# A change to a kernel

A Trainium2 kernel in Tile. Each change is traced through the code before it is run; then its result is given, and at the end why.

## The inputs

From the reference program:

~~~python
D_MODEL = 1024
BATCH = 1
SEQ = 128
DEPTH = 1
DEC_BATCH = 1
DEC_SEQ = 512
PAST_LEN = 128
GRID_W = 64
HEAD_DIM = 64
ATTN_DIM = D_MODEL // 2
N_HEADS = ATTN_DIM // HEAD_DIM
N_KV = 2
KV_GROUP = N_HEADS // N_KV
KV_DIM = N_KV * HEAD_DIM
CONV_DIM = D_MODEL - ATTN_DIM
CONV_WIDTH = 3
D_FF = -(-(8 * D_MODEL) // (3 * 256)) * 256
IN_DIM = ATTN_DIM + 2 * KV_DIM + 3 * CONV_DIM
ROT_PAIRS = HEAD_DIM // 4
ROPE_THETA = 10000.0
Q_BLOCK = 128
RMS_EPS = 1e-6
kernel_name = "hymba_diffusion_prefix_step"
_drawn_inputs = setup_inputs
def setup_inputs(seed: int = 0) -> dict:
    key = jax.random.key(seed)
    ks = jax.random.split(key, 20)
    f = jnp.float32
    nrm = lambda k, shape, s: jax.random.normal(k, shape, f) * s
    return {
        "x_prompt": nrm(ks[0], (BATCH, SEQ, D_MODEL), 1.0),
        "x_sample": nrm(ks[1], (DEC_BATCH, DEC_SEQ, D_MODEL), 1.0),
        "c": nrm(ks[2], (DEC_BATCH, D_MODEL), 1.0),
        "cache_k": nrm(ks[3], (DEC_BATCH, DEPTH, PAST_LEN, N_KV, HEAD_DIM), 1.0),
        "cache_v": nrm(ks[4], (DEC_BATCH, DEPTH, PAST_LEN, N_KV, HEAD_DIM), 1.0),
        "c_ctx": nrm(ks[5], (D_MODEL,), 1.0),
        "norm_mix": 1.0 + nrm(ks[6], (DEPTH, D_MODEL), 0.02),
        "norm_ffn": 1.0 + nrm(ks[7], (DEPTH, D_MODEL), 0.02),
        "w_ada": nrm(ks[8], (DEPTH, D_MODEL, 6 * D_MODEL), 0.5 * D_MODEL ** -0.5),
        "b_ada": nrm(ks[9], (DEPTH, 6 * D_MODEL), 0.02),
        "w_in": nrm(ks[10], (DEPTH, D_MODEL, IN_DIM), D_MODEL ** -0.5),
        "q_norm": 1.0 + nrm(ks[11], (DEPTH, HEAD_DIM), 0.02),
        "k_norm": 1.0 + nrm(ks[12], (DEPTH, HEAD_DIM), 0.02),
        "conv_w": nrm(ks[13], (DEPTH, CONV_WIDTH, CONV_DIM), CONV_WIDTH ** -0.5),
        "attn_out_norm": 1.0 + nrm(ks[14], (DEPTH, ATTN_DIM), 0.02),
        "conv_out_norm": 1.0 + nrm(ks[15], (DEPTH, CONV_DIM), 0.02),
        "w_out": nrm(ks[16], (DEPTH, D_MODEL, D_MODEL), D_MODEL ** -0.5),
        "w_gate_up": nrm(ks[17], (DEPTH, D_MODEL, 2 * D_FF), D_MODEL ** -0.5),
        "w_down": nrm(ks[18], (DEPTH, D_FF, D_MODEL), D_FF ** -0.5),
    }
def setup_inputs(seed=0):
    import zlib
    import numpy as np
    out = dict(_drawn_inputs(seed))
    spreads = {}
    factors = {'norm_mix': 2.856,
     'norm_ffn': 8.0,
     'q_norm': 8.0,
     'k_norm': 3.159,
     'attn_out_norm': 8.0,
     'conv_out_norm': 8.0}
    for name, (base, spread) in spreads.items():
        noise = np.random.default_rng([zlib.crc32(name.encode()), seed]).standard_normal(out[name].shape)
        drawn = base * np.exp(spread * noise) if base else spread * noise
        out[name] = __import__('jax').numpy.asarray(drawn.astype(out[name].dtype))
    for name, factor in factors.items():
        out[name] = (out[name] * factor).astype(out[name].dtype)
    return out
~~~

## The kernel

This version passes the check below. Parts that the changes do not touch are left out, as marked.

~~~python
import itertools
from contextlib import ExitStack
import concourse.bass as bass
import concourse.tile as tile
from concourse import mybir
from concourse.masks import make_identity
from concourse._compat import with_exitstack
F32 = mybir.dt.float32
F32R = mybir.dt.float32r
AF = mybir.ActivationFunctionType
ALU = mybir.AluOpType
AX = mybir.AxisListType
P = 128
D = 1024
KD = D // P
NL = 4
NT = 5
TOK = NT * P
CTX = 4
HD = 64
NH = 8
NKV = 2
GRP = NH // NKV
DFF = 2816
NF = DFF // P
HALF = TOK // 2
NKEY = 640
EPS = 1e-6
CG = 32
SOQ = [0, -300, -300, -300]
P1SEQ = 'm h a 0 1 2 3 4'
P1PRE = ('r0 r1 r2 x0 r3 x1 v0 x2 a0 w0 x3 m0 r4 h00 a1 q02 q01 x4 q00 m1 h01 h10 a2 q03 h11 p0 q04 c0')
XB = 3
XTE = [0, 1, 0, 1, 1, 1, 0, 1, 1, 0]
SEQ = ('k1 c0 q4 k4 C0 k0 K4 Q4 q0 a0 k2 F1 a1 t0 K0 k3 K1 o0 t1 F1 Q0 K2 o1 K3 F1 S0.0 F1 F1 S0.1 F1 q1 '
       'F1 F1 S1.0 F1 T0.0 S1.1 T0.1 F1 T0.2 O0.0 O0.1 S2.0 O0.2 T1.0 F1 T1.1 O1.0 S2.1 T1.2 F1 Q1 F1 '
       'S3.0 F1 r4 O1.1 F1 O1.2 F1 T2.0 F1 T2.1 S3.1 T2.2 F1 q2 F1 O2.0 F1 O2.1 S4.0 O2.2 T3.0 F1 T3.1 '
       'F1 S4.1 O3.0 F1 T3.2 O3.1 F1 S5.0 F1 O3.2 T4.0 F1 T4.1 S5.1 F1 F1 T4.2 O4.0 O4.1 F1 S6.0 O4.2 '
       'T5.0 F1 T5.1 S6.1 F1 O5.0 F1 O5.1 r0 T5.2 F1 F1 Q2 S7.0 O5.2 q3 T6.0 F1 T6.1 F1 O6.0 T6.2 S7.1 '
       'F1 F1 O6.1 S8.0 O6.2 F1 T7.0 F1 F1 S8.1 T7.1 O7.0 F1 F1 T7.2 S9.0 F1 O7.1 F1 O7.2 T8.0 F1 T8.1 '
       'F1 S9.1 O8.0 F1 F1 O8.1 T8.2 F1 T9.0 S10.0 O8.2 F1 T9.1 O9.0 F1 Q3 S10.1 T9.2 O9.1 r1 F1 S11.0 '
       'F1 T10.0 O9.2 F1 F1 S11.1 T10.1 F1 F1 F1 O10.0 S12.0 T10.2 O10.1 T11.0 F1 O10.2 T11.1 F1 S12.1 '
       'T11.2 O11.0 O11.1 F1 O11.2 F1 F1 T12.0 S13.0 F1 T12.1 O12.0 S13.1 F1 T12.2 F1 O12.1 r2 S14.0 '
       'T13.0 F1 F1 O12.2 T13.1 S14.1 F1 F1 O13.0 T13.2 S15.0 O13.1 F1 T14.0 O13.2 S15.1 F1 F1 F1 T14.1 '
       'O14.0 F1 F1 F1 T15.0 O14.1 T14.2 F1 T15.1 F1 F1 F1 O14.2 F1 O15.0 T15.2 F1 O15.1 O15.2')
GB = 6
SOP = [20, 0]
CPP = 50
GSP = 30
GSN = -100
BSE = 60
AOP = 9
NPLAIN = 2
DLA = 5
DTM = 3
DSP = 0
RLA = 8
RLB = 13
G2S = (0, 3)
QEV = '00001'
PPO = ''
RSP = 0
CRP = '0e'
PX = 2
DSI = 0
PT = 2
PRB = 4
PHB = 2
XP = 50
XPL = 400
GSE = 0
TAT = (0, 1)
AWB = 4
AO = 6
SOON = 640
SOW = -850
NA = [0, 1]
QTB = 3
WFB = 3
WHB = 4
AHEAD = 3
OSQ = 2
AFB = 4
LOADS = [0, 0, 0, 0, 2, 1, -1, 0, 3, 3, 2, 2]
O_Q, O_K, O_GB, O_GC, O_U = 0, 512, 768, 1280, 1792
def build(ctx, tc, x_prompt, x_sample, c, cache_k, cache_v, c_ctx, norm_mix, norm_ffn, w_ada, b_ada,
          w_in, q_norm, k_norm, conv_w, attn_out_norm, conv_out_norm, w_out, w_gate_up, w_down,
          rope_c, rope_s, o_prompt, o_sample, o_k, o_v):
    nc = tc.nc
    act, dve, pool, pe, sp = nc.scalar, nc.vector, nc.gpsimd, nc.tensor, nc.sync
    pools = {}
    where = {}
    def open_pool(name, side, names):
        g = tc.tile_pool(name=name, bufs=1, side=side, reuse_waits="tile")
        pools[name] = (g, g.__enter__())
        for n in names.split():
            where[n] = name
    def open_psum(name, bufs):
        g = tc.tile_pool(name=name, bufs=1, space=bass.MemoryType.PSUM, reuse_waits="tile")
        pools["psum"] = (g, g.__enter__())
        pbufs.clear()
        pbufs.update(bufs)
    def close_pool(name):
        pools[name][0].__exit__(None, None, None)
# ... lines 105 to 107 left out
    def T(tag, shape, dt=F32, bufs=1):
        seq[0] += 1
        return pools[where.get(tag, "A")][1].tile(list(shape), dt, tag=tag, bufs=bufs, name=f"{tag}_{seq[0]}")
    def PB(shape=(P, 512), dt=F32, tag="t"):
        seq[0] += 1
        if kept.get(tag):
            w = kept[tag].pop()
            n = 1
            for y in shape[1:]:
                n *= y
            w = w[:, :n] if tag != "s" else w
            if tag != "s" and len(shape) > 2:
                names = "abc"[:len(shape) - 1]
                w = w.rearrange("p (" + " ".join(names) + ") -> p " + " ".join(names), **dict(zip(names, shape[1:])))
            return w
        return pools["psum"][1].tile(list(shape), dt, tag=tag, bufs=pbufs[tag], name=f"p{tag}_{seq[0]}")
    def PS2():
        return PB((P, 2, 512), tag="s")
    def T2(shape, dt=F32):
        return T("t2", shape, dt, 2)
    def f32(ap):
        return ap.bitcast(F32)
    def early(n):
        return tc.high_priority(n)
    def split(hi, lo, src):
        act.activation(hi, src, AF.Copy)
        dve.tensor_tensor(lo, src, f32(hi), ALU.subtract)
    def mm3(out, lh, ll, rh, rl, start, stop, more=False):
        pe.matmul(out, lh, rh, start=start, stop=False, skip_group_check=more)
        pe.matmul(out, lh, rl, start=False, stop=False, skip_group_check=more)
        pe.matmul(out, ll, rh, start=False, stop=stop, skip_group_check=more)
    def rstd_of(ss, n, scale, extra=None, tag="rs"):
        w = ss.shape[1]
        ms = T("ms", (P, w), F32, 4)
        dve.tensor_scalar(ms, ss, scale, EPS, ALU.mult, ALU.add)
        r = T(tag, (P, w), F32, 6)
        pool.tensor_tensor(r, ms, neghalf[:, :w], ALU.pow)
        if extra is not None:
            dve.tensor_scalar_mul(r, r, extra)
        return r
    open_pool("A", "left", "")
    open_pool("F", "right", "of y oz ysum m0 g1 rs5 cp")
    open_pool("H", "right", " ".join(f"hH{k} hL{k}" for k in range(KD)))
    open_pool("B1", "left", "t2 tab selT identr ck cv")
    open_pool("B0", "left", "crow rows rows2 res x xT hF af")
    open_psum("pp1", {"t": 2, "c": 2, "s": 2})
    x_dram = [x_sample[0, t * P:(t + 1) * P, :] for t in range(NL)] + [x_prompt[0]]
# ... lines 155 to 158 left out
    wg = w_gate_up[0].rearrange("(k p) n -> p k n", p=P)
    wd = w_down[0].rearrange("(k p) n -> p k n", p=P)
    order, place, stream_at, phase = [], {}, [0], [0]
    def plan(key, src, ph=0, ring="w", gain=None):
        place[key] = len(order)
        order.append([key, src, ph, ring, gain, None])
    ops = [0]
# ... lines 166 to 184 left out
    sums = {}
    def load(e, later=False):
        key, src, ph, ring, gain, _ = e
        if ring == "op":
# ... lines 189 to 191 left out
        wf = T("aw", (P, a, b), F32, AWB) if ring == "a" else T("wf", (P, a, b), F32, WFB)
# ... lines 193 to 201 left out
    in_pre = [False]
    def load_split(e, wf):
        key, src, ph, ring, gain, _ = e
        a, b = src.shape[1], src.shape[2]
        wh = T(ring + "h", (P, a, b), F32R, WHB)
        wl = T(ring + "l", (P, a, b), F32R, WHB)
# ... lines 208 to 215 left out
        e[5] = (wh, wl)
    def load_next(later=False):
        load(order[stream_at[0]], later)
        stream_at[0] += 1
    def W(key):
        p = place[key]
        while not in_pre[0] and stream_at[0] < len(order):
            nxt = order[stream_at[0]][0][0]
            ahead = AO if nxt == "o" else AOP if nxt in ("g", "u", "op") else AHEAD
            if stream_at[0] > p + ahead or order[stream_at[0]][2] > phase[0]:
                break
            load_next()
        assert order[p][5] is not None, key
        return order[p][5]
    V_MIX, V_FFN, V_AON, V_CON, V_CW = 48, 56, 64, 68, 72
    ADA = [(2, 0), (2, 1), (3, 0), (3, 1), (4, 0), (4, 1)]
    CONV = [(off, ct) for ct in range(4) for off in (O_GC, O_U, O_GB)]
# ... lines 233 to 244 left out
        for kp in range(4):
            plan(("o", j, kp), wo[:, 2 * kp:2 * kp + 2, j * 512:(j + 1) * 512], 2 * j, "w", V_AON + 2 * kp)
    PLAIN, PRODS = ("A11", "A12", "A21", "A22"), ("A11", "S1", "S2", "A12", "S3", "S4", "A22")
    def plan_raw(f, x, ph=3):
        col = f * P + (DFF if x == "u" else 0)
        plan((x, f), wg[:, :, col:col + P], ph, "f")
    def plan_ops(f, names, ph=3):
        for x in names:
            plan(("op", f, x), None, ph, "op")
# ... lines 254 to 261 left out
    def ada1_load(k):
        out = []
        for h in range(2):
            wf = T("af", (P, 4, 2, P), F32, AFB)
            for i, col in enumerate((D + k * P, k * P)):
                sp.dma_start(wf[:, :, i], wa[:, 4 * h:4 * h + 4, col:col + P])
            out.append(wf)
            yield
        ada1[k] = out
        yield
# ... lines 272 to 285 left out
    def x_load():
        xt = T("x", (P, D), F32, NT)
        sp.dma_start(xt, x_dram[len(xs)])
        xs.append(xt)
    def ada1_next(n):
        for _ in range(n):
            next(loads, None)
# ... lines 293 to 312 left out
    def cond_mm(out, k, w):
        g = k % 4
        pe.matmul(out[CG * g:CG * (g + 1)], cp[:, k], w, start=(k < 4), stop=(k >= KD - 4), skip_group_check=True)
    vec = T("vec", (P, 84))
    nb = T("nb", (P, 2, KD))
    def vec_do():
        vps = PB((P, 64))
        pe.transpose(vps, rows, ident[:64, :64])
        dve.tensor_copy(vec[:, 0:64], vps)
        for i, (bo, no) in enumerate(((8, V_MIX), (32, V_FFN))):
            dve.scalar_tensor_tensor(nb[:, i], vec[:, bo:bo + KD], 1.0, vec[:, no:no + KD], ALU.add, ALU.mult)
    modA = [T(f"modA{i}", (P, KD, 2)) for i in range(2)]
    modB = [T(f"modB{i}", (P, KD, 2)) for i in range(2)]
    def mod_evict(i, f0, n, ps_sc, ps_sh):
        no = (V_MIX, V_FFN)[i]
        bo = (0, 24)[i]
        if ps_sc is not None:
            tmp = T("modt", (P, n, 2), F32, 2)
            dve.tensor_tensor(tmp, ps_sc, vec[:, no + f0:no + f0 + n].unsqueeze(2).to_broadcast([P, n, 2]), ALU.mult)
            dve.tensor_tensor(modA[i][:, f0:f0 + n, :], tmp,
                              nb[:, i, f0:f0 + n].unsqueeze(2).to_broadcast([P, n, 2]), ALU.add)
        if ps_sh is not None:
            dve.tensor_tensor(modB[i][:, f0:f0 + n, :], ps_sh,
                              vec[:, bo + f0:bo + f0 + n].unsqueeze(2).to_broadcast([P, n, 2]), ALU.add)
    hH = [T(f"hH{k}", (P, TOK), F32R) for k in range(KD)]
    hL = [T(f"hL{k}", (P, TOK), F32R) for k in range(KD)]
    def ada1_mm(k):
        while k not in ada1:
            ada1_next(1)
        rp = PB((P, 256), tag="c")
        for h, wf in enumerate(ada1[k]):
            for i in range(4):
                cond_mm(rp, 4 * h + i, wf[:, i].rearrange("p a b -> p (a b)"))
        res = T("res", (P, 256), F32, 2)
        dve.tensor_copy(res, rp)
        ada1[k] = res
    def ada1_mod(k):
        res = ada1.pop(k)
        mp = PB((P, 2, 1, 2))
        for i in range(2):
            pe.matmul(mp[:, i, 0], res[:, i * P:(i + 1) * P], sel[:, 0:2], start=True, stop=True)
        mod_evict(0, k, 1, mp[:, 0], mp[:, 1])
# ... lines 355 to 358 left out
        def turn(k):
            pe.transpose(tps[k // 4][:, k % 4 * P:(k % 4 + 1) * P], xs[t][:, k * P:(k + 1) * P], ident)
# ... lines 361 to 388 left out
    def x_norm(t):
        junk = T2((P, D), mybir.dt.bfloat16)
        ss = T("ss", (P, 1), F32, 6)
        act.activation(junk, xs[t], AF.Square, accum_out=ss)
        r = rstd_of(ss, 1, 1.0 / D)
        dve.tensor_scalar_mul(xs[t], xs[t], r)
    identr = T("identr", (P, P), F32R)
    def late_consts(_):
        dve.tensor_copy(identr, ident)
        for cc in range(2):
            dve.tensor_tensor(selT[:, cc], sel[:, cc:cc + 1].to_broadcast([P, P]),
                              ident[:, 2:3].to_broadcast([P, P]), ALU.add)
    qacc = []
    def q_mm(k, t):
        if not qacc:
            qa, qb = PS2(), PS2()
            qacc.extend([qa[:, 0], qa[:, 1], qb[:, 0], qb[:, 1], PB(tag="c")])
        wh, wl = W(("q", k // 2))
        s = slice(t * P, (t + 1) * P)
        mm3(qacc[t], hH[k][:, s], hL[k][:, s], wh[:, k % 2], wl[:, k % 2], k == 0, k == KD - 1)
    def vec2_do():
        vps = PB((P, 20))
        pe.transpose(vps, rows2, ident[:20, :20])
        dve.tensor_copy(vec[:, 64:84], vps)
    gain_rows = {nm: T("gn" + nm, (P, HD)) for nm in "qk"}
    def rows2_load():
        for nm, g in (("q", q_norm), ("k", k_norm)):
            pool.dma_start(gain_rows[nm], g[0].partition_broadcast(P))
        pool.dma_start(rows2[0:4, :], attn_out_norm[0].rearrange("(r q) -> r q", q=P))
        pool.dma_start(rows2[4:8, :], conv_out_norm[0].rearrange("(r q) -> r q", q=P))
        pool.dma_start(rows2[8:20, :], conv_w[0].rearrange("w (r q) -> (w r) q", q=P))
# ... lines 420 to 507 left out
    KA = T("KA", (P, NKV, 768), F32R)
    KB = T("KB", (P, NKV, 768), F32R)
    VS = T("VS", (P, 6, NKV, 2, HD), F32R)
    def k_split(k3):
        st = T("osq", (P, 2, NKV, 2, HD), F32R, OSQ)
        act.activation(st[:, 0], k3.unsqueeze(2).to_broadcast([P, NKV, 2, HD]), AF.Copy)
        dve.tensor_tensor(st[:, 1], k3.unsqueeze(2).to_broadcast([P, NKV, 2, HD]), f32(st[:, 0]), ALU.subtract)
        return st
    def k_turn(st, kt):
        tp = PB((P, 2, NKV, P), F32R)
        for i in range(2):
            for v in range(NKV):
                pe.transpose(tp[:, i, v], st[:, i, v].rearrange("p a d -> p (a d)"), identr)
        ks = slice(kt * P, (kt + 1) * P)
        act.activation(KA[:, :, ks], f32(tp[:, 0]), AF.Copy)
        dve.tensor_copy(KB[:, :, ks], f32(tp[:, 1]))
    def v_store(v3, kt):
        split(VS[:, kt, :, 0, :], VS[:, kt, :, 1, :], v3)
# ... lines 526 to 540 left out
    def q_split(t):
        o3 = head_norm(qraw[t], NH, t, 0)
        st = T("qT", (P, NH, 2, HD), F32R, QTB)
        act.activation(st[:, :, 0], o3, AF.Copy)
        dve.tensor_tensor(st[:, :, 1], o3, f32(st[:, :, 0]), ALU.subtract)
        return st
    def q_turn(st):
        q = T("qT", (P, NH, P), F32R, QTB)
        for g in range(2):
            tp = PB((P, 4, P), F32R)
            for h in range(4):
                pe.transpose(tp[:, h], st[:, 4 * g + h].rearrange("p a d -> p (a d)"), identr)
            act.activation(q[:, 4 * g:4 * g + 4], f32(tp), AF.Copy)
        return q
    g1 = [T("g1", (P, D), F32, 2) for _ in range(2)]
    PADW = 644
    yf = T("y", (P, 4, PADW - 2))
    ysum = T("ysum", (P, PADW - 2))
    CH = [(0, 384), (384, 256)]
    PIECES = [(0, slice(0, 384), slice(0, 384), slice(1, 385)),
              (1, slice(0, 128), slice(384, 512), slice(385, 513)),
              (1, slice(128, 256), slice(512, 640), slice(515, 643))]
    def conv_mm(off, ct, out):
        wh, wl = W(("conv", off, ct))
        for c0, n in CH:
            acc = PB((P, 512), tag="c")[:, :n]
            for k in range(KD):
                pe.matmul(acc, wh[:, k], hH[k][:, c0:c0 + n], start=(k == 0), stop=False)
                pe.matmul(acc, wh[:, k], hL[k][:, c0:c0 + n], start=False, stop=False)
                pe.matmul(acc, wl[:, k], hH[k][:, c0:c0 + n], start=False, stop=(k == KD - 1))
                if k in (2, 5):
                    yield
            out.append(acc)
            yield
# ... lines 575 to 577 left out
        for i, _ in enumerate(conv_mm(O_GC, ct, gps)):
# ... lines 579 to 586 left out
        for i, _ in enumerate(conv_mm(O_U, ct, ups)):
# ... lines 588 to 597 left out
        for i, _ in enumerate(conv_mm(O_GB, ct, bps)):
# ... lines 599 to 641 left out
    def ada_some(n):
        for _ in range(n):
            if next(ada_gen, 0) is None:
                yield
    rB = [None] * NT
    def conv_rms():
        sps = PB((P, NT), tag="c")
        for t in range(NT):
            c0 = t * P + (2 if t == CTX else 0)
            pe.matmul(sps[:, t:t + 1], ysum[:, c0:c0 + P], ones[:, 0:1], start=True, stop=True)
        r = rstd_of(sps, NT, 1.0 / 512, tag="rB")
        rB[:] = [r[:, t:t + 1] for t in range(NT)]
    filler = itertools.chain(*(conv_steps(ct) for ct in range(4)), ada_some(12))
    NFILL = 12 * 6 + 12
    used = [0]
    def F(n=1):
        for _ in range(n):
            if used[0] < NFILL:
                next(filler)
                used[0] += 1
    of = [None] * NT
# ... lines 663 to 689 left out
    GRPS = [(0, 1), (2, 3), (4,)]
    def att_t(u, g):
        kts = GRPS[g]
        n = len(kts)
        tp = PB((P, n, 2, P))
        for i, kt in enumerate(kts):
            for h in range(2):
                pe.transpose(tp[:, i, h], u[3][h][:, kt * P:(kt + 1) * P], ident)
        ph = T("ph", (P, 2, 2, P), F32R, PHB)[:, :n]
        pl = T("pl", (P, 2, 2, P), F32R, PHB)[:, :n]
        with early(SOON):
            split(ph, pl, tp)
        u[4].append((ph, pl))
# ... lines 703 to 708 left out
        last = g == len(GRPS) - 1
# ... lines 710 to 755 left out
    def ctx_t(v):
        tp = PB((P, GRP, P))
        for h in range(GRP):
            pe.transpose(tp[:, h], cu[v][:, h], ident)
        ph = T("ph", (P, GRP, P), F32R, PHB)
        pl = T("pl", (P, GRP, P), F32R, PHB)
        with early(SOON):
            split(ph, pl, tp)
        cu[v] = (ph, pl)
    def ctx_o(v):
        ov = PB((P, 2, 2, P), tag="o")
        w = VS[:, 0, v].rearrange("p a d -> p (a d)")
        for n, x in enumerate(cu[v]):
            pe.matmul(ov.rearrange("p a b q -> p (a b q)"), w, x.rearrange("p h q -> p (h q)"), start=(n == 0), stop=(n == 1))
        e = T2((P, 2, 2, P))
        act.activation(e, ov, AF.Copy)
        att_add(CTX, v, e)
    def att_rms(t):
        sps = PB((P, 1))
        for p in range(2):
            pe.matmul(sps, osq[t][:, p], ones[:, 0:1], start=(p == 0), stop=(p == 1))
        rA[t] = rstd_of(sps, 1, 1.0 / 512, tag="rA")
    def unit(t, v, p):
        return [t, v, p, [], [], None]
    units = [unit(t, v, p) for t in range(NL) for v in range(NKV) for p in range(2)]
    ks, qs = {}, {}
    def k_first():
        ks["c"] = k_split(ck)
        v_store(cv, 1)
    def rms_of(t):
        if t == CTX or t >= 0:
            att_rms(t)
# ... lines 788 to 804 left out
        for _ in range(1):
# ... lines 806 to 814 left out
    LO, HI = slice(0, HALF), slice(HALF, TOK)
    FPOS = [(t + 1) * P for t in range(NL)] + [0]
    x2 = [None] * NT
    x2n = {}
    TORD = [[CTX] + list(range(NL))] * 2
    def h2_turn(t):
        cc = 1 if t == CTX else 0
        for g in range(2):
            tp = PB((P, 4, P))
            for i in range(4):
                k = 4 * g + i
                pe.transpose(tp[:, i], x2n[t][:, k * P:(k + 1) * P], ident)
            for i in range(4):
                k = 4 * g + i
                with early(XPL):
                    act.activation(h2[g][:, i, FPOS[t]:FPOS[t] + P], tp[:, i], AF.Identity,
                                   bias=modB[1][:, k, cc:cc + 1], scale=modA[1][:, k, cc:cc + 1])
    def mix_half(src):
        mh = T("mH", (P, 4, P), F32R, 4)
        ml = T("mL", (P, 4, P), F32R, 4)
        split(mh, ml, src)
        return mh, ml
    g2 = [T("g2", (P, D), F32, 2) for _ in range(2)]
    B, Bsrc = {}, {}
    B, Bsrc = {}, {}
    def b_tile(name):
        w = T("gT", (P, 2, 4, HALF), F32R, 3) if name == "B12" else T(name, (P, 2, 4, HALF), F32R)
        Bsrc[name] = w
        B[name] = [(w[:, 0, i], w[:, 1, i]) for i in range(4)]
    def b_split(name, src, c0, c1):
        if name not in B:
            b_tile(name)
        w = Bsrc[name][:, :, :, c0:c1]
        with early(BSE):
            split(w[:, 0], w[:, 1], src)
    def b_lo(c0, c1):
        for x in range(2):
            b_split(f"B{x + 1}1", h2[x][:, :, c0:c1], c0, c1)
    def b_hi(c0, c1):
        for x in range(2):
            b_split(f"B{x + 1}2", h2[x][:, :, HALF + c0:HALF + c1], c0, c1)
    def b_sums():
        ta, tb = (T("cu", (P, 4, HALF), F32, 3) for _ in range(2))
        b11, b21, b12, b22 = (h2[x][:, :, y] for y in (LO, HI) for x in range(2))
        for name, out, x, y in (("T1", ta, b12, b11), ("T2", ta, b22, ta), ("T3", tb, b22, b12), ("T4", ta, b21, ta)):
            dve.tensor_tensor(out, x, y, ALU.subtract)
            b_split(name, out, 0, HALF)
    for j in range(2):
        cols = slice(j * 512, (j + 1) * 512)
# ... lines 864 to 910 left out
    st, pair, gdram, late = {}, [None, None], [], []
    gd_pool = tc.tile_pool(name="gd", bufs=1, space=bass.MemoryType.DRAM)
    gd = gd_pool.__enter__()
    def FB():
        return PB((P, 512), tag="f")
    def prod(out, f, a, b, start=True, stop=True, more=False):
        w = W(("op", f, a))
        for k in range(4):
            mm3(out[:, :HALF], w[:, 0, k], w[:, 1, k], *B[b][k], start and k == 0, stop and k == 3, more)
    def plain(f, bs, toks, between=None):
        ps = [FB(), FB()]
        for x, a in zip(ps, ("A1", "A2")):
            for i in (1, 2):
                prod(x, f, f"{a}{i}", bs[i - 1], i == 1, i == 2)
                if between and (a, i) == between[0]:
                    between[1]()
        if toks is LO:
# ... lines 928 to 934 left out
    def cu_of(f):
        if f % 2 == 0:
            pair[0] = T("cu", (P, 2, TOK), F32, 3)
        return pair[0][:, f % 2]
    def ff_out(f, cu):
        if f % 2 == 0:
            pair[1] = T("gT", (P, 2048), F32R, 3), cu
            g = pair[1][0][:, 0:768].rearrange("p (a t) -> p a t", a=2)
            src = cu[:, 0:384]
        else:
            g = pair[1][0][:, 768:2048].rearrange("p (a t) -> p a t", a=2)
            src = cu
        with early(GSP if f >= NPLAIN else GSN):
            split(g[:, 0], g[:, 1], src)
        if f % 2 == 0:
            return
        g, ca = pair[1]
        c_lo, c_hi = slice(P, 3 * P), slice(3 * P, TOK)
        s4, g4 = T("sg", (P, 4, 256)), T("gT", (P, 4, 2, 256), F32R, 3)
        with early(GSP if f >= NPLAIN else GSN):
            dve.tensor_tensor(s4[:, 0], ca[:, c_hi], cu[:, c_hi], ALU.add)
            dve.tensor_tensor(s4[:, 2], ca[:, c_lo], ca[:, c_hi], ALU.subtract)
            dve.tensor_tensor(s4[:, 1], s4[:, 0], ca[:, c_lo], ALU.subtract)
            dve.tensor_tensor(s4[:, 3], cu[:, c_lo], s4[:, 1], ALU.subtract)
            split(g4[:, :, 0], g4[:, :, 1], s4)
        d = gd.tile([P, 4096], F32, tag=f"gd{f // 2}", name=f"gd_{f // 2}")
        gdram.append(d)
        def store():
            sp.dma_start(d[:, 0:2048], f32(g))
            sp.dma_start(d[:, 2048:4096], f32(g4.rearrange("p a b t -> p (a b t)")))
        if f == NF - 1:
            late.append(store)
        else:
            store()
    def copy_of(tag, ps):
        x = T(tag, (P, HALF))
        with early(CPP):
            act.activation(x, ps[:, :HALF], AF.Copy)
        return x
    def preload(ps):
        x = FB()
        with early(CPP):
            act.activation(x[:, :HALF], ps[:, :HALF], AF.Copy)
        return x
    def ff_a(f):
        b1 = FB()
        prod(b1, f, "A11", "B11")
        st[f] = [b1, preload(b1), None, None, None]
    def ff_c(f):
        st[f][2] = FB()
        prod(st[f][2], f, "S1", "T1")
        st[f][4] = copy_of("p5", st[f][2])
    def ff_d(f):
        prod(st[f][0], f, "S2", "T2", start=False, more=True)
        st[f][3] = copy_of("u2", st[f][0])
    def ff_e(f):
        b1, b2, b3, u2, p5 = st[f]
        prod(b2, f, "A12", "B21", start=False, more=True)
        cg, cu = T("cg", (P, TOK), F32, 2), cu_of(f)
        act.activation(cg[:, LO], b2[:, :HALF], AF.Silu)
        prod(b1, f, "S3", "T3", start=False, more=True)
        b4 = preload(b1)
        dve.tensor_tensor(cu[:, HI], b1[:, :HALF], p5, ALU.add)
        prod(b3, f, "S4", "B22", start=False, more=True)
        prod(b4, f, "A22", "T4", start=False, more=True)
        dve.tensor_tensor(cu[:, LO], b4[:, :HALF], cg[:, LO], ALU.mult)
        st[f] = cg, cu, b3, u2
    def ff_end(f):
        cg, cu, b3, u2 = st.pop(f)
        dve.tensor_tensor(cg[:, HI], b3[:, :HALF], u2, ALU.add)
        act.activation(cg[:, HI], cg[:, HI], AF.Silu)
        dve.tensor_tensor(cu[:, HI], cu[:, HI], cg[:, HI], ALU.mult)
        ff_out(f, cu)
    for f in range(NF):
        if f == 0:
            plain(0, ("B11", "B21"), LO, (("A1", 2), lambda: h2_turn(TORD[1][-2])))
            b_hi(0, 192)
            phase[0] = 3
            plain(1, ("B11", "B21"), LO, (("A1", 1), lambda: h2_turn(TORD[1][-1])))
            b_hi(192, HALF)
            b_sums()
            for x in range(NPLAIN):
                plain(x, ("B12", "B22"), HI)
        elif f >= NPLAIN:
            ff_a(f)
            ff_c(f)
            if f - 1 in st:
                ff_end(f - 1)
            ff_d(f)
            ff_e(f)
    ff_end(NF - 1)
    for n in ("G", "Y2", "Y1", "GT"):
        close_pool(n)
    open_pool("DG", "left", "tt q dm bb pad")
    open_pool("DR", "left", "r11 r12 r22 r21")
    NPR = NF // 2
    LATE, RIGHT = slice(0, 512), slice(512, D)
    raws, tsum, asrc = {}, {}, [0]
    def raw(q, p):
        if (q, p) not in raws:
            f, c = 2 * p + int(q[0]) - 1, (int(q[1]) - 1) * 512
            raws[q, p] = T("r" + q, (P, 512), F32, NPR)
            sp.dma_start(raws[q, p], wd[:, f, c:c + 512])
        return raws[q, p]
    def a_read(p, where_):
        tag = "wf" if asrc[0] % 5 < 3 else "sx"
        asrc[0] += 1
        d = gdram[p]
        if where_[0] == "S":
            i = int(where_[1]) - 1
            a = T(tag, (P, 2, 256), F32R, 3 if tag == "wf" else 2)
            sp.dma_start(f32(a), d[:, 2048 + 512 * i:2560 + 512 * i].rearrange("p (a t) -> p a t", a=2))
            return a
        base, w, c0, c1 = {"11": (0, 384, 0, 384), "1c": (0, 384, 0, 128), "12": (768, 640, 0, 384), "22": (768, 640, 384, 640)}[where_]
        a = T(tag, (P, 2, c1 - c0), F32R, 3 if tag == "wf" else 2)
        sp.dma_start(f32(a), d[:, base:base + 2 * w].rearrange("p (a t) -> p a t", a=2)[:, :, c0:c1])
        return a
    def sum_of(name, p):
        if name in ("T3", "T2"):
            if name == "T3":
                tsum[p] = T("tt", (P, 512), F32, NPR)
                dve.tensor_tensor(tsum[p], raw("22", p), raw("12", p), ALU.subtract)
            else:
                dve.tensor_tensor(tsum[p], tsum[p], raw("11", p), ALU.add)
            return tsum[p]
        x, y = (raw("12", p), raw("11", p)) if name == "T1" else (raw("21", p), tsum[p])
        dve.tensor_tensor(y, x, y, ALU.subtract)
        return y
    def b_op(name, p):
        src = raw(name[1:], p) if name[0] == "B" else sum_of(name, p)
        w = T(("wh", "wl")[ops[0] % 2], (P, 2, 512), F32R, WHB)
        ops[0] += 1
        split(w[:, 0], w[:, 1], src)
        return w
    sp_order = tc.manual_schedule(engines={mybir.EngineType.SP})
    sp_order.__enter__()
    STAGES = [("B11", "11"), ("B12", "1c"), ("T3", "S3"), ("B21", "12"), ("T2", "S2"), ("T1", "S1"), ("T4", "22"), ("B22", "S4")]
    dsteps = [(i, p) for i in range(len(STAGES)) for p in range(NPR)]
    made, gone = {}, [0]
    raw_order = [(x, p) for x in ("11", "12", "22", "21") for p in range(NPR)]
    def get(n):
        while raw_order and 4 * NPR - len(raw_order) < RLA + n * RLB // 10:
            raw(*raw_order.pop(0))
        for k in range(n, min(gone[0] + DLA, len(dsteps))):
            if k not in made:
                i, p = dsteps[k]
                with early(DSP):
                    a = a_read(p, STAGES[i][1])
                    c = None
                    if i == len(STAGES) - 1:
                        c = T("r11", (P, 2, P), F32R, NPR)
                        sp.dma_start(f32(c), gdram[p][:, 768:2048].rearrange("p (a t) -> p a t", a=2)[:, :, 0:P])
                    made[k] = a, b_op(STAGES[i][0], p), c
        if late:
            late.pop()()
        return made[n]
    def dmm(ps, l, r, first, last, c0=0, n=512):
        for a, (x, y) in enumerate(((0, 0), (0, 1), (1, 0))):
            for c in range(0, n, 256):
                pe.matmul(ps[:, c:c + 256], l[:, x], r[:, y, c0 + c:c0 + c + 256], start=first and a == 0 and c == 0,
                          stop=last and a == 2, skip_group_check=True)
    def g2_step(j, kp):
        w = T("x2n", (P, 2, 512), F32, 2)
        col = 5 * D + j * 512
        sp.dma_start(w, wa[:, 2 * kp:2 * kp + 2, col:col + 512])
        if kp == 0:
            g2acc[0] = T("bb", (P, 2, 512))
        for i in range(2):
            k = 2 * kp + i
            for cc in range(2):
                g = g2acc[0][:, cc]
                if k == 0:
                    dve.tensor_scalar_mul(g, w[:, i], cs[:, k, cc:cc + 1])
                else:
                    dve.scalar_tensor_tensor(g, w[:, i], cs[:, k, cc:cc + 1], g, ALU.mult, ALU.add)
    def g2_out(j):
        cols = slice(j * 512, (j + 1) * 512)
        bb = T("x2n", (P, 512), F32, 2)
        sp.dma_start(bb, b_ada[0, 5 * D + j * 512:5 * D + (j + 1) * 512].partition_broadcast(P))
        for cc in range(2):
            ps = PB()
            pe.matmul(ps, ones, g2acc[0][:, cc], start=True, stop=True)
            dve.tensor_tensor(g2[cc][:, cols], ps, bb, ALU.add)
    g2acc = [None]
    def settle(t, cols, ps, extra=None):
        n = cols.stop - cols.start
        cc = 1 if t == CTX else 0
        dm = T("dm", (P, 512), F32, 2)[:, :n]
        if extra is not None:
            dve.tensor_tensor(dm, ps, extra, ALU.add)
            ps = dm
        dve.tensor_tensor(dm, ps, g2[cc][:, cols], ALU.mult)
        dve.tensor_tensor(x2[t][:, cols], dm, x2[t][:, cols], ALU.add)
        sp.dma_start(o_dram[t][:, cols], x2[t][:, cols])
    X, Q, CX = [FB(), FB()], [FB(), FB()], [FB(), FB()]
    q7 = T("q", (P, 2, 512))
    def stage(i, jobs, end=None):
        cut = NPR - DTM
        for p in range(cut):
            a, b, c = get(i * NPR + p)
            for ps, fn, first, last, done in jobs:
                dmm(ps, fn(a, c), b, first and p == 0, False)
            gone[0] += 1
            if i in G2S and p % 2 == 0:
                g2_step(G2S.index(i), p // 2)
        if i in G2S:
            g2_out(G2S.index(i))
        tail = [get(i * NPR + p) for p in range(cut, NPR)]
        for n, (ps, fn, first, last, done) in enumerate(jobs):
            halves = ((0, 512),) if not (end and n == len(jobs) - 1) else ((0, 256), (256, 256))
            for c0, w in halves:
                for p, (a, b, c) in enumerate(tail):
                    dmm(ps[:, c0:], fn(a, c), b, False, last and p == DTM - 1, c0, w)
                if done:
                    done(c0, w)
        gone[0] += DTM
    def tok(n, base=0):
        return lambda a, c: a[:, :, base + n * P:base + (n + 1) * P]
    def copy(dst, src):
        with early(CPP):
            act.activation(dst, src, AF.Copy)
    def to(t, ps, col, extra=None):
        return lambda c0, w: settle(t, slice(col + c0, col + c0 + w), ps[:, c0:c0 + w], extra)
    stage(0, [(X[n], tok(n, P), True, True, None) for n in range(2)] + [(CX[0], tok(0), True, False, None)])
    stage(1, [(CX[1], tok(0), True, False, None)])
    stage(2, [(Q[n], tok(n), True, True, lambda c0, w, n=n: (copy(q7[:, n], Q[n]), copy(Q[n], X[n]))) for n in range(2)])
    stage(3, [(CX[0], tok(0), False, True, to(CTX, CX[0], 0))] + [(Q[n], tok(n, P), False, True, to(n, Q[n], 0)) for n in range(2)])
    stage(4, [(X[n], tok(n), False, True, lambda c0, w, n=n: copy(Q[n], X[n])) for n in range(2)])
    stage(5, [(Q[n], tok(n), False, True, to(2 + n, Q[n], 512, q7[:, n])) for n in range(2)])
    stage(6, [(X[n], tok(n), False, True, to(2 + n, X[n], 0, q7[:, n])) for n in range(2)])
    stage(7, [(CX[1], lambda a, c: c, False, True, to(CTX, CX[1], 512))] + [(Q[n], tok(n), False, True, to(n, Q[n], 512)) for n in range(2)], True)
    sp_order.__exit__(None, None, None)
    pe_order.__exit__(None, None, None)
    for n in ("psum", "DR", "DG", "X", "A"):
        close_pool(n)
    gd_pool.__exit__(None, None, None)
tile_hymba = with_exitstack(build)
_INS = ["x_prompt", "x_sample", "c", "cache_k", "cache_v", "c_ctx", "norm_mix", "norm_ffn", "w_ada", "b_ada",
        "w_in", "q_norm", "k_norm", "conv_w", "attn_out_norm", "conv_out_norm", "w_out", "w_gate_up", "w_down"]
_OUTS = [((1, 128, 1024), "float32"), ((1, 512, 1024), "float32"),
         ((1, 1, 128, 2, 64), "float32"), ((1, 1, 128, 2, 64), "float32")]
def _rope_constants():
    import numpy as np
    tok = np.arange(512)
    inv = (1.0 / (np.float32(10000.0) ** (np.arange(16, dtype=np.float32) / np.float32(16)))).astype(np.float32)
    cos = np.zeros((512, 2, 2, 16), np.float32)
    sin = np.zeros((512, 2, 2, 16), np.float32)
    for a, pos in enumerate((tok // 64, tok % 64)):
        ang = pos.astype(np.float32)[:, None] * inv
        cos[:, a, 0] = cos[:, a, 1] = np.cos(ang)
        sin[:, a, 0] = -np.sin(ang)
        sin[:, a, 1] = np.sin(ang)
    return cos.reshape(512, 64), sin.reshape(512, 64)
def kernel(**inputs):
    import numpy as _np
    import concourse.bacc as _bacc
    import concourse.tile as _tile
    from concourse import mybir as _mybir
    from concourse.bass_utils import run_bass_kernel_spmd as _run
    nc = _bacc.Bacc("TRN2", target_bir_lowering=False, num_devices=1, dynamic_dma_scratch_size=4096)
    arrays, args = {}, []
    for name in _INS:
# ... lines 1197 to 1200 left out
    for name, a in arrays.items():
        args.append(nc.dram_tensor(name, a.shape, _mybir.dt.from_np(a.dtype), kind="ExternalInput").ap())
    for i, (shape, dtype) in enumerate(_OUTS):
        dt = _mybir.dt.from_np(_np.dtype(dtype))
        args.append(nc.dram_tensor(f"out_{i}_dram", shape, dt, kind="ExternalOutput").ap())
    with _tile.TileContext(nc) as tc:
        tile_hymba(tc, *args)
    r = _run(nc, [arrays], core_ids=[0])
    return tuple(r.results[0][f"out_{i}_dram"] for i in range(len(_OUTS)))
~~~

## The check

Each version is built for the chip and then run in the instruction-level simulator with its race detector on. The run must end, and the outputs must be finite and agree with the reference within bounds. A version can fail by a data race, a semaphore race, a deadlock, NaN or inf, wrong values, a read of memory that it has not written, or a refusal by the build. The simulator fills memory that was never written with NaN and refuses most reads of bytes that still belong to an earlier tile. Tile gives a tile its slot at its first write; tiles of one tag take their slots in the order in which the code first writes them, while other ready work may be reordered; a deadlock over slots is found when the kernel is built. The race detector takes semaphore waits and drains, with what follows from them, as order. Queue order serves between TensorE's matmuls and transposes, except in the row-tile case below; on another engine it does not order a compute instruction's write after an earlier compute instruction's read, whatever the distance. It also counts as data races, when nothing orders them, two engines on one PSUM bank and 32-partition quadrant, reads included; two matmuls from different row tiles of one tiling mode into one bank and quadrant; and two Pool instructions in which different Q7 cores both read or both write the same 16 partitions, the cores being counted from each operand's start partition. A wait on an engine's compute instruction covers its earlier compute instructions. Most reads of SBUF or PSUM bytes last written under another tensor's name are refused, padding included.

## Change 1, to the kernel above

~~~diff
--- before.py
+++ after.py
@@ -51,12 +51,12 @@
 BSE = 60
 AOP = 9
 NPLAIN = 2
-DLA = 5
 DTM = 3
-DSP = 0
-RLA = 8
+AD = 4
+RLA = 4
 RLB = 13
-G2S = (0, 3)
+G2S = [(0, 2), (0, 5), (0, 8), (1, 2), (3, 1), (3, 4), (3, 7), (3, 10)]
+G2O = [(2, 2), (4, 4)]
 QEV = '00001'
 PPO = ''
 RSP = 0
@@ -1025,75 +1025,59 @@
     ff_end(NF - 1)
     for n in ("G", "Y2", "Y1", "GT"):
         close_pool(n)
-    open_pool("DG", "left", "tt q dm bb pad")
-    open_pool("DR", "left", "r11 r12 r22 r21")
+    open_pool("DG", "left", "cp1 cp5 cu2 dm bb ad")
+    open_pool("DR", "left", "fa fb")
     NPR = NF // 2
-    LATE, RIGHT = slice(0, 512), slice(512, D)
-    raws, tsum, asrc = {}, {}, [0]
+    raws, asrc, ops2 = {}, [0], [0]
     def raw(q, p):
-        if (q, p) not in raws:
-            f, c = 2 * p + int(q[0]) - 1, (int(q[1]) - 1) * 512
-            raws[q, p] = T("r" + q, (P, 512), F32, NPR)
-            sp.dma_start(raws[q, p], wd[:, f, c:c + 512])
-        return raws[q, p]
-    def a_read(p, where_):
-        tag = "wf" if asrc[0] % 5 < 3 else "sx"
+        x = q[0]
+        if (x, p) not in raws:
+            raws[x, p] = T("f" + "ab"[int(x) - 1], (P, D), F32, NPR)
+            if x == "1":
+                sp.dma_start(raws[x, p], wd[:, 2 * p])
+        if x == "2" and (q, p) not in raws:
+            raws[q, p] = None
+            c = (int(q[1]) - 1) * 512
+            sp.dma_start(raws[x, p][:, c:c + 512], wd[:, 2 * p + 1, c:c + 512])
+        c = (int(q[1]) - 1) * 512
+        return raws[x, p][:, c:c + 512]
+    SRC = [("wf", 3), ("sx", 2), ("ad", AD)]
+    SEQ_A = [t for t, n in SRC for _ in range(n)]
+    def a_read(p, name):
+        tag = SEQ_A[asrc[0] % len(SEQ_A)]
         asrc[0] += 1
         d = gdram[p]
-        if where_[0] == "S":
-            i = int(where_[1]) - 1
-            a = T(tag, (P, 2, 256), F32R, 3 if tag == "wf" else 2)
-            sp.dma_start(f32(a), d[:, 2048 + 512 * i:2560 + 512 * i].rearrange("p (a t) -> p a t", a=2))
-            return a
-        base, w, c0, c1 = {"11": (0, 384, 0, 384), "1c": (0, 384, 0, 128), "12": (768, 640, 0, 384), "22": (768, 640, 384, 640)}[where_]
-        a = T(tag, (P, 2, c1 - c0), F32R, 3 if tag == "wf" else 2)
-        sp.dma_start(f32(a), d[:, base:base + 2 * w].rearrange("p (a t) -> p a t", a=2)[:, :, c0:c1])
+        if name[0] == "S":
+            i = int(name[1]) - 1
+            src = d[:, 2048 + 512 * i:2560 + 512 * i].rearrange("p (a t) -> p a t", a=2)
+        else:
+            base, w, c0, c1 = {"11": (0, 384, 0, 384), "12": (768, 640, 0, 384), "22": (768, 640, 384, 640)}[name]
+            src = d[:, base:base + 2 * w].rearrange("p (a t) -> p a t", a=2)[:, :, c0:c1]
+        a = T(tag, (P, 2, src.shape[2]), F32R, dict(SRC)[tag])
+        sp.dma_start(f32(a), src)
         return a
-    def sum_of(name, p):
-        if name in ("T3", "T2"):
-            if name == "T3":
-                tsum[p] = T("tt", (P, 512), F32, NPR)
-                dve.tensor_tensor(tsum[p], raw("22", p), raw("12", p), ALU.subtract)
-            else:
-                dve.tensor_tensor(tsum[p], tsum[p], raw("11", p), ALU.add)
-            return tsum[p]
-        x, y = (raw("12", p), raw("11", p)) if name == "T1" else (raw("21", p), tsum[p])
+    def ctx_read(p):
+        c = T("x2n", (P, 2, P), F32R, 2)
+        sp.dma_start(f32(c), gdram[p][:, 768:2048].rearrange("p (a t) -> p a t", a=2)[:, :, 0:P])
+        return c
+    def b_sum(name, p):
+        x, y = {"T1": ("12", "11"), "T2": ("22", "11"), "T3": ("22", "12"), "T4": ("21", "11")}[name]
+        x, y = raw(x, p), raw(y, p)
         dve.tensor_tensor(y, x, y, ALU.subtract)
-        return y
     def b_op(name, p):
-        src = raw(name[1:], p) if name[0] == "B" else sum_of(name, p)
-        w = T(("wh", "wl")[ops[0] % 2], (P, 2, 512), F32R, WHB)
-        ops[0] += 1
+        src = raw(name[1:] if name[0] == "B" else "12" if name == "T3" else "11", p)
+        w = T(("wh", "wl")[ops2[0] % 2], (P, 2, 512), F32R, WHB)
+        ops2[0] += 1
         split(w[:, 0], w[:, 1], src)
         return w
-    sp_order = tc.manual_schedule(engines={mybir.EngineType.SP})
-    sp_order.__enter__()
-    STAGES = [("B11", "11"), ("B12", "1c"), ("T3", "S3"), ("B21", "12"), ("T2", "S2"), ("T1", "S1"), ("T4", "22"), ("B22", "S4")]
-    dsteps = [(i, p) for i in range(len(STAGES)) for p in range(NPR)]
-    made, gone = {}, [0]
-    raw_order = [(x, p) for x in ("11", "12", "22", "21") for p in range(NPR)]
-    def get(n):
-        while raw_order and 4 * NPR - len(raw_order) < RLA + n * RLB // 10:
-            raw(*raw_order.pop(0))
-        for k in range(n, min(gone[0] + DLA, len(dsteps))):
-            if k not in made:
-                i, p = dsteps[k]
-                with early(DSP):
-                    a = a_read(p, STAGES[i][1])
-                    c = None
-                    if i == len(STAGES) - 1:
-                        c = T("r11", (P, 2, P), F32R, NPR)
-                        sp.dma_start(f32(c), gdram[p][:, 768:2048].rearrange("p (a t) -> p a t", a=2)[:, :, 0:P])
-                    made[k] = a, b_op(STAGES[i][0], p), c
-        if late:
-            late.pop()()
-        return made[n]
     def dmm(ps, l, r, first, last, c0=0, n=512):
         for a, (x, y) in enumerate(((0, 0), (0, 1), (1, 0))):
             for c in range(0, n, 256):
                 pe.matmul(ps[:, c:c + 256], l[:, x], r[:, y, c0 + c:c0 + c + 256], start=first and a == 0 and c == 0,
                           stop=last and a == 2, skip_group_check=True)
-    def g2_step(j, kp):
+    g2acc = [None]
+    def g2_step(n):
+        j, kp = n // 4, n % 4
         w = T("x2n", (P, 2, 512), F32, 2)
         col = 5 * D + j * 512
         sp.dma_start(w, wa[:, 2 * kp:2 * kp + 2, col:col + 512])
@@ -1115,10 +1099,10 @@
             ps = PB()
             pe.matmul(ps, ones, g2acc[0][:, cc], start=True, stop=True)
             dve.tensor_tensor(g2[cc][:, cols], ps, bb, ALU.add)
-    g2acc = [None]
-    def settle(t, cols, ps, extra=None):
-        n = cols.stop - cols.start
+    def settle(t, c0, ps, extra=None):
+        n = ps.shape[1]
         cc = 1 if t == CTX else 0
+        cols = slice(c0, c0 + n)
         dm = T("dm", (P, 512), F32, 2)[:, :n]
         if extra is not None:
             dve.tensor_tensor(dm, ps, extra, ALU.add)
@@ -1126,43 +1110,91 @@
         dve.tensor_tensor(dm, ps, g2[cc][:, cols], ALU.mult)
         dve.tensor_tensor(x2[t][:, cols], dm, x2[t][:, cols], ALU.add)
         sp.dma_start(o_dram[t][:, cols], x2[t][:, cols])
-    X, Q, CX = [FB(), FB()], [FB(), FB()], [FB(), FB()]
-    q7 = T("q", (P, 2, 512))
-    def stage(i, jobs, end=None):
-        cut = NPR - DTM
+    def keep(tag, pss):
+        c = T(tag, (P, 2, 512))
+        for n in range(2):
+            with early(CPP):
+                act.activation(c[:, n], pss[n], AF.Copy)
+        return c
+    X, V, CX = [FB(), FB()], [FB(), FB()], [FB(), FB()]
+    Y = []
+    def tok(n):
+        return lambda a, c: a[:, :, n * P:(n + 1) * P]
+    STAGES = [("11", ("B11", "B12"), [(X, 0, tok(1), 0, 1, 1), (X, 1, tok(2), 0, 1, 1), (CX, 0, tok(0), 0, 1, 0), (CX, 1, tok(0), 1, 1, 0)]),
+              ("S1", ("T1",), [(V, 0, tok(0), 0, 1, 0), (V, 1, tok(1), 0, 1, 0)]),
+              ("S2", ("T2",), [(X, 0, tok(0), 0, 0, 1), (X, 1, tok(1), 0, 0, 1)]),
+              ("12", ("B21",), [(Y, 0, tok(1), 0, 1, 1), (Y, 1, tok(2), 0, 1, 1), (CX, 0, tok(0), 0, 0, 1)]),
+              ("S3", ("T3",), [(X, 0, tok(0), 0, 0, 1), (X, 1, tok(1), 0, 0, 1)]),
+              ("S4", ("B22",), [(V, 0, tok(0), 0, 0, 1), (V, 1, tok(1), 0, 0, 1), (CX, 1, lambda a, c: c, 0, 0, 1)]),
+              ("22", ("T4",), [(X, 0, tok(0), 0, 0, 1), (X, 1, tok(1), 0, 0, 1)])]
+    dsteps = [(i, p) for i in range(len(STAGES)) for p in range(NPR)]
+    raw_order = [("11", p) for p in range(NPR)] + [("22", p) for p in range(NPR)] + [("21", p) for p in range(NPR)]
+    made, gone, mops, rused, g2n = {}, [0], [0], [0], [0]
+    def ahead():
+        while raw_order and rused[0] < RLA + gone[0] * RLB // 10:
+            raw(*raw_order.pop(0))
+            rused[0] += 1
+        k = len(made)
+        while k < len(dsteps) and k < gone[0] + len(SEQ_A):
+            i, p = dsteps[k]
+            n = len(STAGES[i][1])
+            if mops[0] - sum(len(STAGES[dsteps[m][0]][1]) for m in range(gone[0])) + n > 2 * WHB - 1:
+                break
+            c = ctx_read(p) if i == 5 else None
+            made[k] = [a_read(p, STAGES[i][0]), [], c]
+            for x in STAGES[i][1]:
+                made[k][1].append(b_op(x, p))
+            for at, name in SUMS:
+                if at == i:
+                    b_sum(name, p)
+            mops[0] += n
+            k += 1
+            if late:
+                late.pop()()
+    SUMS = [(0, "T1"), (1, "T2"), (3, "T3"), (2, "T4")]
+    sp_order = tc.manual_schedule(engines={mybir.EngineType.SP})
+    sp_order.__enter__()
+    for i, (_, _, jobs) in enumerate(STAGES):
+        if i == 3:
+            Y.extend((PB(), PB()))
+        last = i == len(STAGES) - 1
+        cut = NPR - DTM if last else NPR
         for p in range(cut):
-            a, b, c = get(i * NPR + p)
-            for ps, fn, first, last, done in jobs:
-                dmm(ps, fn(a, c), b, first and p == 0, False)
+            ahead()
+            a, bs, c = made[i * NPR + p]
+            for bank, n, fn, o, first, fin in jobs:
+                dmm(bank[n], fn(a, c), bs[o], bool(first) and p == 0, bool(fin) and p == NPR - 1)
             gone[0] += 1
-            if i in G2S and p % 2 == 0:
-                g2_step(G2S.index(i), p // 2)
-        if i in G2S:
-            g2_out(G2S.index(i))
-        tail = [get(i * NPR + p) for p in range(cut, NPR)]
-        for n, (ps, fn, first, last, done) in enumerate(jobs):
-            halves = ((0, 512),) if not (end and n == len(jobs) - 1) else ((0, 256), (256, 256))
-            for c0, w in halves:
-                for p, (a, b, c) in enumerate(tail):
-                    dmm(ps[:, c0:], fn(a, c), b, False, last and p == DTM - 1, c0, w)
-                if done:
-                    done(c0, w)
-        gone[0] += DTM
-    def tok(n, base=0):
-        return lambda a, c: a[:, :, base + n * P:base + (n + 1) * P]
-    def copy(dst, src):
-        with early(CPP):
-            act.activation(dst, src, AF.Copy)
-    def to(t, ps, col, extra=None):
-        return lambda c0, w: settle(t, slice(col + c0, col + c0 + w), ps[:, c0:c0 + w], extra)
-    stage(0, [(X[n], tok(n, P), True, True, None) for n in range(2)] + [(CX[0], tok(0), True, False, None)])
-    stage(1, [(CX[1], tok(0), True, False, None)])
-    stage(2, [(Q[n], tok(n), True, True, lambda c0, w, n=n: (copy(q7[:, n], Q[n]), copy(Q[n], X[n]))) for n in range(2)])
-    stage(3, [(CX[0], tok(0), False, True, to(CTX, CX[0], 0))] + [(Q[n], tok(n, P), False, True, to(n, Q[n], 0)) for n in range(2)])
-    stage(4, [(X[n], tok(n), False, True, lambda c0, w, n=n: copy(Q[n], X[n])) for n in range(2)])
-    stage(5, [(Q[n], tok(n), False, True, to(2 + n, Q[n], 512, q7[:, n])) for n in range(2)])
-    stage(6, [(X[n], tok(n), False, True, to(2 + n, X[n], 0, q7[:, n])) for n in range(2)])
-    stage(7, [(CX[1], lambda a, c: c, False, True, to(CTX, CX[1], 512))] + [(Q[n], tok(n), False, True, to(n, Q[n], 512)) for n in range(2)], True)
+            if g2n[0] < 8 and (i, p) in G2S:
+                g2_step(g2n[0])
+                g2n[0] += 1
+            if (i, p) in G2O:
+                g2_out(G2O.index((i, p)))
+        if i == 0:
+            p1 = keep("cp1", X)
+        elif i == 1:
+            p5 = keep("cp5", V)
+        elif i == 2:
+            u2 = keep("cu2", X)
+        elif i == 3:
+            settle(CTX, 0, CX[0])
+            for n in range(2):
+                settle(n, 0, Y[n], p1[:, n])
+        elif i == 4:
+            for n in range(2):
+                settle(2 + n, 512, X[n], p5[:, n])
+        elif i == 5:
+            for n in range(2):
+                settle(n, 512, V[n], u2[:, n])
+            settle(CTX, 512, CX[1])
+        else:
+            ahead()
+            for bank, n, fn, o, first, fin in jobs:
+                for c0, w in ((0, 512),) if n == 0 else ((0, 256), (256, 256)):
+                    for p in range(cut, NPR):
+                        a, bs, c = made[i * NPR + p]
+                        dmm(bank[n][:, c0:], fn(a, c), bs[o], False, p == NPR - 1, c0, w)
+                    settle(2 + n, c0, bank[n][:, c0:c0 + w])
     sp_order.__exit__(None, None, None)
     pe_order.__exit__(None, None, None)
     for n in ("psum", "DR", "DG", "X", "A"):
~~~

### Trace

1. The diff, in order.
   - Constants: `DLA`, `DSP` go; `AD = 4`, `RLA = 4`; `G2S` becomes (stage, p) pairs; `G2O` is new.
   - Pools: `DG` holds cp1 cp5 cu2 dm bb ad; `DR` holds fa fb.
   - `raw`: whole 1024-column rows for odd blocks (fa), two half DMAs for the others (fb).
   - `a_read`: rotates wf x3, sx x2, ad x4. `ctx_read` uses x2n with 2 slots.
   - `b_sum` works in place. `b_op` uses `ops2`.
   - `get` and `stage` become `ahead` and a seven-stage loop. Banks: X, V, CX from tag f, Y from tag t.
   - `settle` takes a start column. `keep` copies PSUM to SBUF. `g2_step(n)` is spread over eight points.

2. Do the in-place sums give the right operands? Stage 0 splits B11 and B12, then T1 writes 11 <- 12-11. Stage 1 splits that, then T2 writes 11 <- 22-11 = B22-B12+B11. Stage 2 splits that, then T4 writes 11 <- B21-T2. Stage 3 splits B21, then T3 writes 12 <- B22-B12. Stage 4 reads "12" (T3), stage 5 reads "22" unmodified, stage 6 reads "11" (T4). The old `sum_of` gave the same four values. Output and second input coincide exactly, and both are SBUF fp32 on DVE. In stages 0 to 2 the ACT half of the split of 11 reads the same tile before the sum, and stage 0's split of 12 comes before T3's write of it, so Tile records each WAR.

3. Do the bank sums match? P1 is in X, copied to p1. V = S1*T1, copied to p5. X += S2*T2, copied to u2. Y = A12*B21, output Y+p1. X += S3*T3, output X+p5 to tokens 2+n at column 512. V += S4*B22, output V+u2 to tokens n at column 512. X += A22*T4, output X to tokens 2+n at column 0. The old jobs formed the same four combinations. Context: CX[0] = A11*B11 + A12*B21, CX[1] = A11*B12 + c*B22, also matching. The token slices tok(1), tok(2) equal the old tok(n,P).

4. Accumulation flags. `start=first and a == 0 and c == 0` fires once per bank at p=0. The c=256 half then finds clear bits and overwrites, as the Trainium skill's PSUM page says for a matmul without first_mm. Stage 2 reopens X with start False; its bits are still set, since last_mm has no effect and ACT reads do not change bits. It therefore adds onto P1. V in stage 5 and CX in stages 3 and 5 behave the same way. X, V and CX are six tiles, each in its own bank, so no start clears a neighbour.

5. Banks of tag t. `g2_out(0)` at (2,2) takes two, Y takes two at stage 3, and `g2_out(1)` at (4,4) takes two after the settles have read Y. With two slots, no user needs a third live tile. The bank table for this phase is unseen; `PT = 2` stands among the constants. If t had a single slot, Y[1] could not be placed while Y[0] is live. Nothing printed says it is one.

6. Does `raw` ever return unwritten bytes? raw("11",0) allocates fa0 and loads 1024 columns, so raw("12",0) is covered. raw("22",p) allocates fb p and loads columns 512:1024; raw("21",p) finds ("2",p), not ("21",p), and loads 0:512. All eleven tiles of each tag stay live in eleven slots, with no rotation.

7. Window of `ahead`. At gone=0: stage 0 adds n=2 per step, mops 2, 4, 6, then 8 > 7 breaks, so three steps are made. In a one-operand stage seven are in flight. wh and wl alternate, so seven cover at most four of one tag and WHB is 4. Source tiles: at most seven live against nine slots. At gone=g the window is empty of later needs if step g is unmade, and n <= 7 admits it, so `made[i * NPR + p]` always exists. At the tail gone=74 and `ahead()` covers 74, 75, 76.

8. Can `ctx_read` lock SP? x2n has two slots, yet steps run up to six ahead. ctx0 is traced at gone=49 (step 55), after the bb load of `g2_out(1)`. ctx2 (step 57) is traced at gone=51 and waits for the PE to finish step 55. SP is in manual order, so everything behind it waits. What does step 55 need? ctx0 and a55, both ahead of ctx2 on SP, and b55, which ACT and DVE split from a raw loaded earlier; steps 51 to 54 were loaded earlier; the raws are exhausted (4+51*13//10 = 70 > 33). The stage-4 output DMAs sit behind ctx2, but no PE instruction reads them. In general ctx p waits for ctx p-2, whose own load and a-tile precede it. The stall costs time only.

9. g2 order. n=0..3 at (0,2),(0,5),(0,8),(1,2), then output 0 at (2,2). n=4..7 in stage 3, output 1 at (4,4). The bb accumulator's second tile is first written at (3,1), after the first is consumed. Column 0 settles first occur after stage 3, column 512 after stage 4: both halves are written in time.

10. The late store. `late.pop()()` now runs after the first made step, later on SP than raws fa0..fa3 and a_read(0). If one of those overlaid the gT tiles that the store reads, SP would wait on its own later entry. Before: r11 slots 0..7 (16384 B) at DR's base, after a 34816 B DG. Now: fa0..3 (16384 B) after a DG of cp1, cp5, cu2 (12288), dm 4096, bb 4096, ad 4*3072 = 12288, in total 32768. The range moves down 2048 B. gT is 3*10240 = 30720 B; if its pool lies at the base, where closing GT last suggests, fa starts above it. The opening of that pool is left out, so this rests on the printed close order. No DG tile is written before the store: the first `g2_step` is at p=2 and ad is first used at step 5. a_read(10) is traced after the store, so DRAM order holds.

11. Space. DR: 22*4096 = 90112, equal to the old 44*2048. DG shrinks from 34816 to 32768. Nothing grows.

12. Tail halves. PE writes columns 256:512 while DVE settles 0:256 of the same bank. Tile orders same-bank pairs of two engines, so there is no collision. `settle` reads one PSUM input per DVE instruction, the extra being SBUF.

13. Weighing. The algebra, flags, window and slot order all close. The riskiest new access is `ctx_read` on two x2n slots, closed by step 55's loads preceding ctx2 on SP. The residual doubt is the fa placement against gT and the t slot count. The forecast is a pass.

Verdict before the run: it passes the check (chance of passing: 77 in 100).

### Result

The version passed the check.

## Why change 1 passed

A near version deadlocked:

~~~text
DeadlockException: Deadlock detected!
Tile wh_1448_7935 (needed by I-7936, InstActivation from kernel.py::133) is waiting for a slot of tag 'wh' of pool 'A' (bufs=4); all of that tag's slots are held by wh_1427_7767, wh_1431_7803, wh_1435_7839, wh_1442_7880.
Tile pf_1439_7876 (needed by I-7884, InstMatmult from kernel.py::1076) is waiting for a slot of tag 'f' of pool 'pp4' (bufs=6); all of that tag's slots are held by pf_1311_6974, pf_1312_6975, pf_1313_6976, pf_1314_6977, pf_1315_6978, pf_1316_6979.
[cut]
~~~

From that version to this one:

~~~diff
--- before.py
+++ after.py
@@ -1157,5 +1157,5 @@
     for i, (_, _, jobs) in enumerate(STAGES):
         if i == 3:
-            Y.extend((FB(), FB()))
+            Y.extend((PB(), PB()))
         last = i == len(STAGES) - 1
         cut = NPR - DTM if last else NPR
~~~

The easiest place to break was the PSUM home of `Y`. `X, V, CX` take six tiles through `FB()`, and the message gives tag `f` six slots. When stage 3 first writes `Y`, none can be released. `X` is still accumulated in stages 4 and 6, `V` in stage 5, `CX[0]` in stage 3 itself and `CX[1]` in stage 5. `Y.extend((PB(), PB()))` puts the pair under tag `t` instead. Its other users here are `g2_out(0)` at (2, 2), already read, and `g2_out(1)` at (4, 4), which comes after the settles of `Y`.

The near version wrote `Y.extend((FB(), FB()))`. Its message shows `pf_1439_7876`, likely `Y[0]`, waiting at matmul I-7884 while `pf_1311_6974` to `pf_1316_6979`, likely the six tiles above, hold every `f` slot. They are freed only after later matmuls, which `pe_order` presumably keeps behind I-7884; its opening is left out. The `wh` wait likely follows: prefetched operands hold all four slots until the stuck matmuls run. The deciding rule, that a tile needs a free slot of its own tag at its first write, comes from the message and the check.

On a chip. No chip run of this version is shown, and a pass in the simulator leaves that open.

The trace in hindsight. The forecast was right. Step 5 decided it by following tag `t` through its users; with step 4's six `f` tiles it holds the real cause, though neither says why `Y` cannot use `f`. The last step ranked `ctx_read` as riskiest, and the near version broke at `Y`.

Step 1 is false in "for odd blocks (fa)": `wd[:, 2 * p]` reads the even-numbered blocks, and fb takes `2 * p + 1`.

Step 5 took two `t` slots from `PT = 2`, a guess at an unseen table. Step 10 placed gT by the close order, also a guess. The pass bears out the first: both `Y` tiles are live together through stage 3, so tag `t` has at least two slots, and the six `f` tiles leave only two of the eight banks. It rules out a build deadlock from the second without showing the layout. It also settles step 8's doubt about two `x2n` slots.

To carry over. When a reordered accumulation keeps more PSUM tiles live at once, count the live tiles of each tag at every new tile's first write against its slots. Where they fill the slots, check that the holders are not all released only after a matmul queued behind that write.
